# A change to a kernel

A Trainium2 kernel in raw Bass. Each change is traced through the code before it is run; then its result is given, and at the end why.

## The inputs

From the reference program:

~~~python
D_MODEL = 1024
BATCH = 1
SEQ = 512
DEPTH = 2
DEC_BATCH = 1
DEC_SEQ = 32
PAST_LEN = 128
CHUNK = 64
BAND_CHUNKS = 8
HEAD_DIM = 64
A_HEADS = 8
B_HEADS = 8
B_KEY_DIM = 64
B_VAL_DIM = 64
D_A = A_HEADS * HEAD_DIM
D_B = B_HEADS * B_KEY_DIM
AB_IN = 3 * D_A + 4 * D_B
REL_CLIP = 128
HGRN_BLOCK = 16
CONV_WIDTH = 3
N_GROUPS = 4
EXPERTS_PER_GROUP = 8
N_EXPERTS = N_GROUPS * EXPERTS_PER_GROUP
TOP_K_IN_GROUP = 2
D_EXPERT = 256
N_AB = (DEPTH + 1) // 2
N_C = DEPTH // 2
RMS_EPS = 1e-6
NEG_INF = -1e30
kernel_name = "chunk_band_hgrn2_shortconv_hmoe_step"
_drawn_inputs = setup_inputs
def setup_inputs(seed: int = 0) -> dict:
    key = jax.random.key(seed)
    ks = jax.random.split(key, 32)
    f32 = jnp.float32
    nrm = lambda k, shape, scale: jax.random.normal(k, shape, f32) * scale
    L_A = min(BAND_CHUNKS * CHUNK, PAST_LEN)
    return {
        "x_prompt": nrm(ks[0], (BATCH, SEQ, D_MODEL), 1.0),
        "x_sample": nrm(ks[1], (DEC_BATCH, DEC_SEQ, D_MODEL), 1.0),
        "cache_a_k": nrm(ks[2], (N_AB, DEC_BATCH, L_A, A_HEADS, HEAD_DIM), 1.0),
        "cache_a_v": nrm(ks[3], (N_AB, DEC_BATCH, L_A, A_HEADS, HEAD_DIM), 1.0),
        "state_hgrn": nrm(ks[4], (N_AB, DEC_BATCH, B_HEADS, B_KEY_DIM, B_VAL_DIM), 0.3),
        "state_conv": nrm(ks[5], (N_C, DEC_BATCH, CONV_WIDTH - 1, D_MODEL), 0.5),
        "norm_mix": 1.0 + nrm(ks[6], (DEPTH, D_MODEL), 0.01),
        "norm_ffn": 1.0 + nrm(ks[7], (DEPTH, D_MODEL), 0.01),
        "w_in_ab": nrm(ks[8], (N_AB, D_MODEL, AB_IN), D_MODEL ** -0.5),
        "w_out_ab": nrm(ks[9], (N_AB, D_A + D_B, D_MODEL), (D_A + D_B) ** -0.5),
        "q_norm": 1.0 + nrm(ks[10], (N_AB, HEAD_DIM), 0.01),
        "k_norm": 1.0 + nrm(ks[11], (N_AB, HEAD_DIM), 0.01),
        "rel_bias": nrm(ks[12], (N_AB, A_HEADS, 2 * REL_CLIP + 1), 0.1),
        "hgrn_lb_logits": nrm(ks[13], (N_AB + 1, D_B), 0.5),
        "hgrn_out_norm": 1.0 + nrm(ks[14], (N_AB, D_B), 0.01),
        "w_in_c": nrm(ks[15], (N_C, D_MODEL, 3 * D_MODEL), D_MODEL ** -0.5),
        "conv_w": nrm(ks[16], (N_C, CONV_WIDTH, D_MODEL), CONV_WIDTH ** -0.5),
        "w_out_c": nrm(ks[17], (N_C, D_MODEL, D_MODEL), D_MODEL ** -0.5),
        "w_group": nrm(ks[18], (DEPTH, D_MODEL, N_GROUPS), D_MODEL ** -0.5),
        "b_group": nrm(ks[19], (DEPTH, N_GROUPS), 0.01),
        "w_expert": nrm(ks[20], (DEPTH, D_MODEL, N_EXPERTS), D_MODEL ** -0.5),
        "b_expert": nrm(ks[21], (DEPTH, N_EXPERTS), 0.01),
        "w1": nrm(ks[22], (DEPTH, N_EXPERTS, D_MODEL, D_EXPERT), D_MODEL ** -0.5),
        "w3": nrm(ks[23], (DEPTH, N_EXPERTS, D_MODEL, D_EXPERT), D_MODEL ** -0.5),
        "w2": nrm(ks[24], (DEPTH, N_EXPERTS, D_EXPERT, D_MODEL), D_EXPERT ** -0.5),
    }
def setup_inputs(seed=0):
    import zlib
    import numpy as np
    out = dict(_drawn_inputs(seed))
    spreads = {}
    factors = {}
    for name, (base, spread) in spreads.items():
        noise = np.random.default_rng([zlib.crc32(name.encode()), seed]).standard_normal(out[name].shape)
        drawn = base * np.exp(spread * noise) if base else spread * noise
        out[name] = __import__('jax').numpy.asarray(drawn.astype(out[name].dtype))
    for name, factor in factors.items():
        out[name] = (out[name] * factor).astype(out[name].dtype)
    return out
~~~

## The kernel

This version passes the check below. Parts that the changes do not touch are left out, as marked.

~~~python
from contextlib import ExitStack
import numpy as np
import concourse.bass as bass
from concourse import mybir
F32 = mybir.dt.float32
F32R = mybir.dt.float32r
BF16 = mybir.dt.bfloat16
I32 = mybir.dt.int32
U32 = mybir.dt.uint32
ALU = mybir.AluOpType
ACT = mybir.ActivationFunctionType
AX = mybir.AxisListType
P = 128
D = 1024
KT = D // P
SEQ, DEC, PAST = 512, 32, 128
T = SEQ + DEC
NC = 5
ROWS = [128, 128, 128, 128, 32]
HALF = T // 2
NH, HD = 8, 64
DA = NH * HD
# ... lines 23 to 29 stand in the diff
DE = 256
CAP = 64
ROUNDS = -(-T // CAP)
NR = NG + NE
GROUPS = [4, 3, 5, 6, 0, 1, 2]
HG = DA // 2
UNITS = [NC, NC, 4, 4, 4, 4, 4, 4, NC, NC, NC, NC, NC, NC]
UNIT_END = [sum(UNITS[:n + 1]) for n in range(14)]
FIRST = [end - units for end, units in zip(UNIT_END, UNITS)]
MASKED = -1e30
DROP = 1100
SLOTS = [2, 3, 0, 1, 4, 5]
def hmoe_step(nc, x_prompt, x_sample, cache_a_k, cache_a_v, state_hgrn, state_conv, norm_mix, norm_ffn,
# ... lines 43 to 45 left out
    ctx = ExitStack()
    KB = 1024
    BASE = 16512
    def at(name, kb, shape, dt=F32):
        return nc.alloc_sbuf_tensor_at(name, shape, dt, offset=BASE + int(kb * KB))
    def sem(name):
        return ctx.enter_context(nc.semaphore(name))
    with ctx:
        H = at("H", 0, [P, NC, D])
        ident = at("ident", 20, [P, P])
        upper = at("upper", 20.5, [P, P])
        ones = at("ones", 21, [P, P])
        blk_mask = at("blk_mask", 22, [P, P])
# ... lines 59 to 61 left out
        def small(name, n, dt=F32):
            nonlocal sm
# ... lines 64 to 72 stand in the diff
        rev8 = small("rev8", EPG)
        epsc = small("epsc", 1)
# ... lines 75 to 85 left out
        hss = small("hss", 2 * NH)
        hms = small("hms", 2 * NH)
        hrs = small("hrs", 2 * NH)
# ... lines 89 to 95 stand in the diff
        cnt_i = small("cnt_i", 2, I32)
        assert sm <= 28, sm
        gmix = at("gmix", 28, [P, D])
        gffn = at("gffn", 32, [P, D])
        RING = 36
# ... lines 101 to 104 left out
        MISC = 169
# ... lines 106 to 110 left out
        HI = RING + 48
        q_tok = at("q_tok", HI, [P, NC, DA])
        k_tok = at("k_tok", HI + 10, [P, NC, DA])
        tab_rows = at("tab_rows", HI + 10, [12 + 3 * KT, P])
# ... lines 115 to 153 stand in the diff
        MOE = 180
        xr = [at(f"xr{i}", 28 + 4 * i, [P, D]) for i in range(2)]
# ... lines 156 to 173 left out
        earlier = at("earlier", MOE + 4.625, [P, 2, NC, NE])
# ... lines 175 to 187 left out
        u = at("u", MISC + 17, [P, UW])
        hc = [at(f"hc{i}", MISC + 21.5 + 1.25 * i, [P, HALF]) for i in range(2)]
# ... lines 190 to 196 stand in the diff
        tab_mm = sem("tab_mm"); rev_ok = sem("rev_ok")
        gmix_in = sem("gmix_in"); gffn_in = sem("gffn_in"); tab_in = sem("tab_in");
        pool_c = sem("pool_c"); const_ok = sem("const_ok")
# ... lines 200 to 202 left out
        dch = sem("dch"); ach = sem("ach")
# ... lines 204 to 206 left out
        z_mm = sem("z_mm"); z_free = [sem(f"z_free{b}") for b in range(4)]
        f_ok = sem("f_ok"); ln_ok = sem("ln_ok"); cum_ok = sem("cum_ok"); exp_ok = sem("exp_ok")
        hg_ok = sem("hg_ok")
        qsq_ok = sem("qsq_ok"); qms_ok = sem("qms_ok"); qrt_ok = sem("qrt_ok"); qk_ok = sem("qk_ok")
# ... lines 211 to 219 stand in the diff
        wo_in = [sem(f"wo_in{s}") for s in range(2)]
# ... lines 221 to 235 left out
        lbm_ok = sem("lbm_ok"); lbe_ok = sem("lbe_ok")
# ... lines 237 to 242 stand in the diff
            return l * len([j for j in range(NE) if SLOTS[j % 6] == s]) + e // 6 + 1
# ... lines 244 to 252 left out
        def bc(ap, shape):
            return ap.to_broadcast(shape)
        zeroed = []
        @block.sync
        def _(sp):
            def x_load(c):
                src = x_prompt[0, c * P:(c + 1) * P, :] if c < 4 else x_sample[0, :, :]
                sp.dma_start(H[0:ROWS[c], c, :], src).then_inc(rows_in[c], 16)
            def group_load(n, parts=1):
                first = GROUPS[n // 2] * DA + (n % 2) * HG
# ... lines 263 to 291 left out
            sp.wait_ge(z_mm, UNIT_END[-1])
            for a in range(4):
                sp.dma_start(bias[32 * a:32 * a + 32, :, :],
                             bass.AP(revs_dram.tensor, P - 1 - 32 * a, [[639, 32], [32 * 640, NH], [1, 512]])).then_inc(bias_in, 16)
# ... lines 296 to 312 stand in the diff
                for part, w in enumerate((w1, w3)):
# ... lines 314 to 334 left out
            def mixture(l):
# ... lines 336 to 366 left out
                both = y_dram[l].rearrange("(r b) d -> r (b d)", b=2)
                for c in range(NC):
                    for i in range(2):
                        first = i * T + c * P
# ... lines 371 to 406 left out
            for c in range(NC):
                sp.wait_ge(h_ok, 3 * NC + c + 1)
                dst = y_prompt[0, c * P:(c + 1) * P, :] if c < 4 else y_sample[0, :, :]
# ... lines 410 to 412 left out
        def _(pool):
            tie = Chain(pool, pool_c)
            def tri(t, view, pattern, base, mult, op, fill=0.0):
                tie(pool.affine_select(out=view, in_=view, compare_op=op, fill=fill, base=base, pattern=pattern,
                                       channel_multiplier=mult))
# ... lines 418 to 424 left out
            tri(upper, upper[:], [[1, P]], 0, -1, ALU.is_gt)
# ... lines 426 to 435 stand in the diff
            tie(pool.iota(rev8[:], [[-1, EPG]], base=EPG, channel_multiplier=0, allow_small_or_imprecise_dtypes=True))
# ... lines 437 to 450 left out
            for n in range(14):
# ... lines 452 to 478 stand in the diff
                    pool.indirect_dma_start(xr[i][:, :], None, x_dram[l][:, :], bass.IndirectOffsetOnAxis(ap=index.bitcast(U32), axis=0),
                                            bounds_check=T - 1, oob_is_err=False).then_inc(done, 16)
                def scatter(i, index, done):
                    pool.indirect_dma_start(y_dram[l][:, :], bass.IndirectOffsetOnAxis(ap=index.bitcast(U32), axis=0),
                                            ys[i][:, :], None, bounds_check=4 * T - 1, oob_is_err=False).then_inc(done, 16)
# ... lines 484 to 512 left out
        def _(pe):
# ... lines 514 to 531 left out
            def unit(n, a):
# ... lines 533 to 536 left out
                if 2 <= n < 8:
                    m, half = a // 2, a % 2
                    t = slice(half * HALF, (half + 1) * HALF)
                    out, cols = bank[u_ % 4][:, 0:HALF], slice(m * P, (m + 1) * P)
# ... lines 541 to 559 left out
            for c in range(NC):
# ... lines 561 to 564 left out
                if c == NC - 1:
                    pe.wait_ge(tab_in, 16 * 3)
                    rows = 12 + 3 * KT
                    pe.transpose(bank[4][:, 0:rows], tab_rows[:, :], ident[0:rows, 0:rows]).then_inc(tab_mm, 1)
# ... lines 569 to 659 stand in the diff
                    last = pe.transpose(bank[7][:, m * P:(m + 1) * P], kc[:, m * P:(m + 1) * P], ident[:])
                last.then_inc(kc_mm, 1)
            def scores(j):
                c, m = divmod(j, 4)
                n = ROWS[c]
                if j > 0:
                    pe.wait_ge(s_ok, 2 * j)
                if c == 4:
# ... lines 668 to 674 stand in the diff
                        pe.matmul(bank[par][0:DEC, 0:PAST], q, kcT[head, m, :], start=True, stop=True)
                        pe.matmul(bank[par][0:DEC, PAST:PAST + DEC], q, kT[head, m, SEQ:T], start=True, stop=True).then_inc(s_mm, 1)
# ... lines 677 to 688 left out
            def values(j):
                c, m = divmod(j, 4)
                n = ROWS[c]
                pe.wait_ge(pT_a, j + 1)
                pe.wait_ge(pT_d, j + 1)
                if m == 0 and c >= 2:
                    pe.wait_ge(zn_ok, c - 1)
                for b, (k0, nk) in enumerate(keys(c)):
                    v = va[:, b, :] if c < 4 else (vc[:, :], va[0:DEC, 4, :])[b]
                    for par in range(2):
# ... lines 699 to 702 left out
            def sums_along(c):
# ... lines 704 to 707 left out
                for par in range(2):
                    last = pe.matmul(bank[6][64 * par:64 * par + 64, :].rearrange("p (m t) -> p m t", m=4)[:, :, 0:n],
                                     ones[0:n, 0:64], dg[0:n, par, :, 0:n], start=True, stop=True)
                last.then_inc(rb_mm, 1)
# ... lines 712 to 717 stand in the diff
                    values(t - 2)
# ... lines 719 to 741 left out
            def mixture(l):
# ... lines 743 to 752 left out
                for c in range(NC):
                    p0, t0 = (0, c * P) if c < 2 else (64, (c - 2) * P)
# ... lines 755 to 863 left out
        def _(act):
# ... lines 865 to 906 left out
            act.activation(lbe[:], lbe[:], ACT.Exp).then_inc(lbe_ok, 1)
            for n in range(6):
                if n == 2:
# ... lines 910 to 918 stand in the diff
                    un = FIRST[n + 2] + b
                    m, half = 2 * (n % 2) + b // 2, b % 2
                    act.wait_ge(z_mm, un + 1)
                    act.activation(dst[:, m, half * HALF:(half + 1) * HALF], bank[un % 4][:, 0:HALF], fn).then_inc(z_free[un % 4], 1)
            for i in range(4 * NC):
# ... lines 924 to 927 left out
                act.wait_ge(z_mm, un + 1)
                if i >= 2:
                    act.wait_ge(qms_ok, i - 1)
                act.activation(qsq[i % 2][0:n, :], bank[un % 4][0:n, 0:HG], ACT.Square).then_inc(qsq_ok, 1)
# ... lines 932 to 937 stand in the diff
                    group_hi(13 + hh_)
                act.wait_ge(z_mm, un + 1)
# ... lines 940 to 962 stand in the diff
            def soft(i):
                c, n = i // NH, ROWS[i // NH]
                w = P * (c + 1) if c < 4 else PAST + DEC
                act.wait_ge(s_ok, i + 1)
# ... lines 967 to 981 left out
            for t in range(NP + 4):
# ... lines 983 to 998 left out
                    prob_copy(t - 1)
# ... lines 1000 to 1005 stand in the diff
                    act.activation(kcT[:], bank[7][:, :].rearrange("p (m t) -> p m t", m=4), ACT.Copy).then_inc(kc_ok, 1)
# ... lines 1007 to 1067 left out
        def _(dve):
# ... lines 1069 to 1128 left out
            dve.wait_ge(gffn_in, 16 * 3)
            tie(dve.tensor_scalar(qgain[:], qgain[:], HD ** -0.5, None, ALU.mult))
# ... lines 1131 to 1138 stand in the diff
                dve.tensor_scalar(fT[:, m, :], fT[:, m, :], lbs[:, m:m + 1], lb[:, m:m + 1], ALU.mult, ALU.add).then_inc(f_ok, 1)
            dve.wait_ge(f_ok, 4)
# ... lines 1141 to 1157 stand in the diff
                tie(dve.tensor_scalar(gateT[:, m, :], gateT[:, m, :], onorm[:, m:m + 1], None, ALU.mult))
            for i in range(4 * NC):
                un, c, n = 34 + i, i % NC, ROWS[i % NC]
                dst, gain = (q_tok, qgain) if i < 2 * NC else (k_tok, kgain)
# ... lines 1162 to 1169 left out
                dve.tensor_scalar(hms[0:n, sl], hss[0:n, sl], 1.0 / HD, EPS, ALU.mult, ALU.add).then_inc(qms_ok, 1)
                dve.wait_ge(qrt_ok, i + 1)
                tie(dve.reciprocal(hrs[0:n, sl], hms[0:n, sl]))
                dve.tensor_tensor(d, bank[un % 4][0:n, 0:HG].rearrange("p (h d) -> p h d", d=HD),
# ... lines 1174 to 1240 stand in the diff
            def score_max(i):
# ... lines 1242 to 1247 left out
                dve.tensor_tensor_reduce(out=sneg[i % 2][0:n, 0:w], in0=bank[i % 2][0:n, 0:w], in1=bias[0:n, h, b0:b0 + w],
                                         scale=-1.0, scalar=-MASKED, op0=ALU.add, op1=ALU.min,
# ... lines 1250 to 1275 left out
            def heads_lo(c):
                n = ROWS[c]
                dve.wait_ge(zAh_ok, c + 1)
                dve.tensor_tensor(zA_lo[:, :, c * P:c * P + n], zA[:, :, 0:n],
                                  zA_hi[:, :, c * P:c * P + n].bitcast(F32), ALU.subtract).then_inc(zA_ok, 1)
            for t in range(NP + 4):
# ... lines 1282 to 1287 stand in the diff
                    sums_diagonal(t // 4 - 1)
                if t == 3:
                    dve.wait_ge(z_hi, 1)
                    dve.tensor_tensor(zB_lo[:], zB[:], zB_hi[:].bitcast(F32), ALU.subtract).then_inc(z_lo, 1)
# ... lines 1292 to 1308 left out
            def route(l):
# ... lines 1310 to 1345 left out
                both = [P, 2, NC, NE]
# ... lines 1347 to 1492 left out
def kernel(**inputs):
# ... lines 1494 to 1499 left out
    for name in _INS:
        a = _np.ascontiguousarray(inputs[name])
        arrays[f"in_{name}_dram"] = a
        args.append(nc.dram_tensor(f"in_{name}_dram", a.shape, _mybir.dt.from_np(a.dtype), kind="ExternalInput").ap())
    for i, shape in enumerate(_OUTS):
        args.append(nc.dram_tensor(f"out_{i}_dram", shape, _mybir.dt.float32, kind="ExternalOutput").ap())
# ... lines 1506 to 1508 left out
~~~

## The check

Each version is built for the chip and then run in the instruction-level simulator with its race detector on. The run must end, and the outputs must be finite and agree with the reference within bounds. A version can fail by a data race, a semaphore race, a deadlock, NaN or inf, wrong values, a read of memory that it has not written, or a refusal by the build. The simulator fills memory that was never written with NaN and refuses most reads of bytes that still belong to an earlier tile.

## Change 1, to the kernel above

~~~diff
--- before.py
+++ after.py
@@ -23,7 +23,8 @@
 CH = 64
 REL = 128
 BLK = 16
-NBLK = T // BLK
+PAIR = 2 * BLK
+NPR = T // PAIR
 EPS = 1e-6
 NG, EPG = 4, 8
 NE = NG * EPG
@@ -64,9 +65,6 @@
             t = at(name, sm, [P, n], dt)
             sm += -(-n * 4 // 32) * 32 / KB
             return t
-        blk_sel = small("blk_sel", 4)
-        even = small("even", 1)
-        odd = small("odd", 1)
         frame_no = small("frame_no", NC)
         frame_ok = small("frame_ok", NC)
         rev4 = small("rev4", NG)
@@ -89,7 +87,7 @@
         rsum = small("rsum", NC * NH)
         rinv = small("rinv", 2 * NH)
         nmaxs = small("nmaxs", NC * NH)
-        dec = small("dec", 4 * NBLK)
+        dec = small("dec", 2 * 4 * NPR)
         biasr = small("biasr", NR)
         row_no = small("row_no", 2 * NC)
         cnt = small("cnt", 4)
@@ -115,39 +113,38 @@
         rel = at("rel", HI + 11, [NH, 2 * REL + 1])
         rev = at("rev", HI + 12.5, [NH, 640])
         kinT = at("kinT", HI + 20, [P, 4, T])
-        koutT = at("koutT", HI + 28.5, [P, 4, T])
+        cumT = at("cumT", HI + 28.5, [P, 4, T])
         qdecT = at("qdecT", HI + 37, [P, 4, T])
         fT = at("fT", 132, [P, 4, T])
         gateT = at("gateT", 140.5, [P, 4, T])
         kcT = at("kcT", 149, [P, 4, P])
         va = at("va", MISC, [P, NC, DA])
         vb = at("vb", MISC + 10, [P, NC, DA])
-        qT = at("qT", MISC + 20, [P, 4, T])
-        kT = at("kT", MISC + 28.5, [P, 4, T])
+        qT = at("qT", HI, [P, NC, 4, P])
+        kT = at("kT", HI + 28.5, [P, 4, T])
         bias = at("bias", 152, [P, NH, 512])
         zB = at("zB", 132, [P, 4, T])
         reset = at("reset", HI + 45.5, [P, T])
-        st = [at(f"st{i}", RING + 9 * i, [P, 9, 4, HD]) for i in range(2)]
-        kout = at("kout", MISC + 20, [P, 4, DA])
-        vx = [at(f"vx{i}", RING + 22 + 4 * i, [P, NH, 2, HD]) for i in range(2)]
-        am = [at(f"am{i}", RING + 30 + 4 * i, [P, 2, 4, P]) for i in range(2)]
-        ot = at("ot", RING + 38, [P, DA])
-        osq = at("osq", RING + 40, [P, DA])
-        dS = at("dS", RING + 42, [P, 4, HD])
-        sneg = [at(f"sneg{i}", HI + 2 * i, [P, 512]) for i in range(2)]
-        pr = [at(f"pr{i}", HI + 4 + 2 * i, [P, 512]) for i in range(2)]
-        prT = [at(f"prT{i}", HI + 8 + 2 * i, [P, 4, P]) for i in range(2)]
-        dg = at("dg", HI + 12, [P, 2, 4, P])
+        st = at("st", RING, [P, NPR + 2, 4, HD])
+        tmpS = at("tmpS", RING + 20, [P, 4, HD])
+        am = [at(f"am{i}", RING + 32 + 4 * i, [P, 2, 4, P]) for i in range(2)]
+        kr = [at(f"kr{i}", RING + 40 + 2 * i, [P, DA]) for i in range(2)]
+        ot = at("ot", RING + 44, [P, DA])
+        osq = at("osq", RING + 46, [P, DA])
+        sneg = [at(f"sneg{i}", MISC + 20 + 2 * i, [P, 512]) for i in range(2)]
+        pr = [at(f"pr{i}", MISC + 24 + 2 * i, [P, 512]) for i in range(2)]
+        prT = [at(f"prT{i}", MISC + 28 + 2 * i, [P, 4, P]) for i in range(2)]
+        dg = at("dg", MISC + 32, [P, 2, 4, P])
         rb = at("rb", 132, [P, 4, P])
         zA = at("zA", 134, [P, 4, P])
-        kc = at("kc", HI + 16, [P, DA])
-        vc = at("vc", HI + 18, [P, DA])
+        kc = at("kc", 140.5, [P, DA])
+        vc = at("vc", 142.5, [P, DA])
         qsq = [at(f"qsq{i}", 149 + i, [P, HG]) for i in range(2)]
         wo = [at(f"wo{s}", RING + 32 * s, [P, KT, 512]) for s in range(2)]
         wo_lo = [at(f"wo_lo{s}", RING + 32 * s, [P, KT, 512], F32R) for s in range(2)]
-        wo_hi = [at("wo_hi0", RING + 16, [P, KT, 512], F32R), at("wo_hi1", MISC + 20, [P, KT, 512], F32R)]
+        wo_hi = [at("wo_hi0", RING + 16, [P, KT, 512], F32R), at("wo_hi1", 152, [P, KT, 512], F32R)]
         zA_hi = at("zA_hi", HI + 20, [P, 4, T], F32R)
-        zB_hi = at("zB_hi", HI + 28.5, [P, 4, T], F32R)
+        zB_hi = at("zB_hi", HI + 10, [P, 4, T], F32R)
         zB_lo = at("zB_lo", HI + 37, [P, 4, T], F32R)
         zA_lo = at("zA_lo", MISC + 10, [P, 4, T], F32R)
         wr = at("wr", MISC + 36.5, [P, KT, NR])
@@ -190,7 +187,8 @@
         cv = at("cv", MISC + 24, [P, T])
         hist = at("hist", MISC + 26.25, [P, KT, 2])
         tails = at("tails", MISC + 26.5, [P, 2, KT, 2])
-        bank = [ctx.enter_context(nc.psum_tensor(f"bank{i}", [P, 512], F32)) for i in range(8)]
+        banks = ctx.enter_context(nc.psum_tensor("banks", [P, 8, 512], F32))
+        bank = [banks[:, i, :] for i in range(8)]
         revs_dram = nc.dram_tensor("rev_bias_copies", [NH, 32, 640], F32, kind="Internal").ap()
         x_dram = [nc.dram_tensor(f"x_rows{i}", [T, D], F32, kind="Internal").ap() for i in range(2)]
         y_dram = [nc.dram_tensor(f"y_rows{i}", [2 * T * 2, 512], F32, kind="Internal").ap() for i in range(2)]
@@ -211,9 +209,9 @@
         v_ok = sem("v_ok"); out_dma = sem("out_dma"); qkT_mm = sem("qkT_mm"); qkT_ok = sem("qkT_ok")
         rb_dma = sem("rb_dma"); bias_in = sem("bias_in");
         cache_in = sem("cache_in"); kc_mm = sem("kc_mm"); kc_ok = sem("kc_ok"); st_in = sem("st_in")
-        ko_mm = sem("ko_mm"); ko_ok = sem("ko_ok"); vx_ok = sem("vx_ok"); a_mm = sem("a_mm"); a_ok = sem("a_ok")
+        ko_mm = sem("ko_mm"); ko_ok = sem("ko_ok"); a_mm = sem("a_mm"); a_ok = sem("a_ok")
         u_mm = sem("u_mm"); st_ok = sem("st_ok"); o_mm = sem("o_mm"); osq_ok = sem("osq_ok"); hms_ok = sem("hms_ok")
-        os_ok = sem("os_ok"); zt_ok = sem("zt_ok"); zt_mm = sem("zt_mm"); orms_ok = sem("orms_ok"); zB_ok = sem("zB_ok")
+        zt_ok = sem("zt_ok"); zt_mm = sem("zt_mm"); orms_ok = sem("orms_ok"); zB_ok = sem("zB_ok")
         s_mm = sem("s_mm"); s_ok = sem("s_ok"); p_ok = sem("p_ok"); pT_mm = sem("pT_mm")
         pT_a = sem("pT_a"); pT_d = sem("pT_d"); pv_mm = sem("pv_mm"); dg_ok = sem("dg_ok"); rb_mm = sem("rb_mm"); rb_ok = sem("rb_ok"); zn_ok = sem("zn_ok")
         zAh_ok = sem("zAh_ok"); zA_ok = sem("zA_ok")
@@ -237,6 +235,11 @@
         woc_in = [sem(f"woc_in{s}") for s in range(2)]
         NXT = 2 * NC
         PAIRS = NE // 2
+        gated = banks[:, 2:4, 256:512]
+        def key_rows(c):
+            return bank[4 + c].rearrange("p (a n) -> p a n", a=2) if c < 2 else banks[:, 0:2, 256:512]
+        def state_of(g):
+            return g if g < NPR - 1 else NPR
         block = ctx.enter_context(nc.Block())
         def fetched(l, e):
             s = SLOTS[e % 6]
@@ -296,17 +299,15 @@
             sp.wait_ge(v_ok, 2 * NC)
             sp.dma_start(nv_p[0, 0].rearrange("(c p) h d -> p c (h d)", p=P), va[:, 0:4, :]).then_inc(out_dma, 16)
             sp.dma_start(nv_s[0, 0, PAST - DEC:].rearrange("t h d -> t (h d)"), va[0:DEC, 4, :]).then_inc(out_dma, 16)
-            sp.wait_ge(o_mm, 3)
+            sp.dma_start(st[:, NPR, :, :], state_hgrn[0, 0].rearrange("(a b) k v -> (b k) a v", b=2)).then_inc(st_in, 16)
             sp.wait_ge(st_ok, 4)
-            sp.dma_start(st[0][:, 0, :, :], state_hgrn[0, 0].rearrange("(a b) k v -> (b k) a v", b=2)).then_inc(st_in, 16)
-            sp.dma_start(nh_p[0, 0].rearrange("(a b) k v -> (b k) a v", b=2), st[1][:, 8, :, :]).then_inc(out_dma, 16)
+            sp.dma_start(nh_p[0, 0].rearrange("(a b) k v -> (b k) a v", b=2), st[:, NPR - 1, :, :]).then_inc(out_dma, 16)
             sp.wait_ge(st_ok, 5)
-            sp.dma_start(nh_s[0, 0].rearrange("(a b) k v -> (b k) a v", b=2), st[0][:, 2, :, :]).then_inc(out_dma, 16)
+            sp.dma_start(nh_s[0, 0].rearrange("(a b) k v -> (b k) a v", b=2), st[:, NPR + 1, :, :]).then_inc(out_dma, 16)
             sp.wait_ge(zB_ok, NC)
             sp.wait_ge(out_dma, 16 * 8)
             for s in range(2):
                 sp.dma_start(wo[s][:], w_out_ab[0, :, s * 512:(s + 1) * 512].rearrange("(k p) n -> p k n", p=P)).then_inc(wo_in[s], 16)
-            sp.wait_ge(qkT_mm, 2 * NC)
             sp.dma_start(kc[:], cache_a_k[0, 0].rearrange("t h d -> t (h d)")).then_inc(cache_in, 16)
             sp.dma_start(vc[:], cache_a_v[0, 0].rearrange("t h d -> t (h d)")).then_inc(cache_in, 16)
             def w13_load(l, e, s, done):
@@ -426,10 +427,10 @@
             tie(pool.memset(ones[:], 1.0))
             tie(pool.memset(blk_mask[:], 1.0))
             tri(blk_mask, blk_mask[:], [[1, P]], 0, -1, ALU.is_ge)
-            tri(blk_mask, blk_mask[:].rearrange("p (b t) -> p b t", t=BLK), [[-BLK, P // BLK], [0, BLK]], 0, 1, ALU.is_ge)
-            tie(pool.memset(blk_sel[:], 1.0))
-            tri(blk_sel, blk_sel[:], [[-32, 4]], 0, 1, ALU.is_ge)
-            tri(blk_sel, blk_sel[:], [[32, 4]], BLK - 1, -1, ALU.is_ge)
+            tri(blk_mask, blk_mask[:].rearrange("p (b t) -> p b t", t=PAIR), [[-PAIR, P // PAIR], [0, PAIR]], 0, 1, ALU.is_ge)
+            tie(pool.memset(vb[32:64, 4, :], 0.0))
+            tie(pool.memset(vb[64:128, 4, :], 0.0))
+            zeroed.append(tie.n)
             tie(pool.iota(slot_no[:], [[0, 2], [1, CAP]], base=0, channel_multiplier=0, allow_small_or_imprecise_dtypes=True))
             tie(pool.iota(frame_no[:], [[P, NC]], base=0, channel_multiplier=1, allow_small_or_imprecise_dtypes=True))
             tie(pool.iota(rev4[:], [[-1, NG]], base=NG, channel_multiplier=0, allow_small_or_imprecise_dtypes=True))
@@ -452,27 +453,11 @@
                 pool.wait_ge(w_hi, n + 1)
                 pool.tensor_tensor(wab_lo[n % 3][:], wab[n % 3][:], wab_hi[n % 3][:].bitcast(F32), ALU.subtract).then_inc(w_lo, 1)
             split.n = 14
-            pool.wait_ge(z_mm, UNIT_END[-1])
-            tie(pool.memset(kout[:], 0.0))
-            zeroed.append(tie.n)
-            for b in range(4):
-                pool.wait_ge(z_free[b], 16)
-            for c in range(NC):
-                n = ROWS[c]
-                v = vb[0:n, c, :].rearrange("p (h d) -> p h d", h=NH)
-                if c >= 2:
-                    pool.wait_ge(o_mm, c - 1)
-                if c == 4:
-                    tie(pool.memset(vx[0][32:64], 0.0))
-                    tie(pool.memset(vx[0][64:128], 0.0))
-                for i, own in enumerate((even, odd)):
-                    last = pool.tensor_tensor(vx[c % 2][0:n, :, i, :], v, bc(own[0:n, :].unsqueeze(2), [n, NH, HD]), ALU.mult)
-                last.then_inc(vx_ok, 1)
             pool.wait_ge(zB_ok, NC)
             for s in range(2):
                 pool.wait_ge(wo_in[s], 16)
                 if s == 1:
-                    pool.wait_ge(s_mm, NC * NH)
+                    pool.wait_ge(s_ok, NC * NH)
                 split([wo[s][:]], [wo_hi[s][:]], [wo_lo[s][:]])
             for l in range(2):
                 def fetch(i, index, done):
@@ -569,91 +554,103 @@
                 unit(0, c)
                 if c + 2 < NC:
                     norm_transpose(0, c + 2)
+            def rows_T(i):
+                kind, c = divmod(i, NC)
+                src = (q_tok, k_tok)[kind]
+                pe.wait_ge(qk_ok, 2 * NC * kind + NC + c + 1)
+                if i >= 2:
+                    pe.wait_ge(qkT_ok, i - 1)
+                for m in range(4):
+                    last = pe.transpose(bank[6 + i % 2][:, m * P:m * P + ROWS[c]], src[0:ROWS[c], c, m * P:(m + 1) * P],
+                                        ident[0:ROWS[c], 0:ROWS[c]])
+                last.then_inc(qkT_mm, 1)
+            def hgrn_keys(c):
+                if c == 0:
+                    pe.wait_ge(hg_ok, 2)
+                if c >= 2:
+                    pe.wait_ge(ko_ok, c)
+                for m in range(4):
+                    last = pe.transpose(key_rows(c)[0:ROWS[c], m // 2, m % 2 * P:(m % 2 + 1) * P], kinT[:, m, c * P:c * P + ROWS[c]], ident[:])
+                last.then_inc(ko_mm, 1)
+            def hgrn_products(c):
+                n, t0 = ROWS[c], c * P
+                if c < 2:
+                    pe.wait_ge(ko_ok, 2)
+                if c > 0:
+                    pe.wait_ge(a_ok, c)
+                for m in range(4):
+                    for par in range(2):
+                        head = slice(64 * par, 64 * par + 64)
+                        last = pe.matmul(bank[4 + par][0:n, m * P:m * P + n], kinT[head, m, t0:t0 + n],
+                                         qdecT[head, m, t0:t0 + n], start=True, stop=True)
+                last.then_inc(a_mm, 1)
+            def hgrn_updates(c):
+                pe.wait_ge(ko_ok, c + 1)
+                if c == 0:
+                    for b in range(4):
+                        pe.wait_ge(z_free[b], 16)
+                else:
+                    pe.wait_ge(st_ok, c)
+                for m in range(4):
+                    for r in range(ROWS[c] // PAIR):
+                        rows = slice(PAIR * r, PAIR * r + PAIR)
+                        for par in range(2):
+                            cols = slice((2 * m + par) * HD, (2 * m + par + 1) * HD)
+                            last = pe.matmul(bank[r][64 * par:64 * par + 64, m * HD:(m + 1) * HD], kr[c % 2][rows, cols],
+                                             vb[rows, c, cols], start=True, stop=True, tile_position=(PAIR * r, 64 * par))
+                last.then_inc(u_mm, 1)
+            def hgrn_out(c):
+                n, t0 = ROWS[c], c * P
+                if c == 0:
+                    pe.wait_ge(qkT_ok, 2 * NC)
+                    pe.wait_ge(pool_c, zeroed[1])
+                else:
+                    pe.wait_ge(zt_ok, c)
+                pe.wait_ge(a_ok, c + 1)
+                pe.wait_ge(st_ok, c + 1)
+                for m in range(4):
+                    out = [bank[6 + par][:, m * HD:(m + 1) * HD] for par in range(2)]
+                    for par in range(2):
+                        h = 2 * m + par
+                        last = pe.matmul(out[par][0:n, :], am[c % 2][:, par, m, 0:n], vb[:, c, h * HD:(h + 1) * HD], start=True, stop=False)
+                    for r in range(n // PAIR):
+                        if c == 0 and r == 0:
+                            continue
+                        for par in range(2):
+                            head = slice(64 * par, 64 * par + 64)
+                            last = pe.matmul(out[par][PAIR * r:PAIR * r + PAIR, :], qdecT[head, m, t0 + PAIR * r:t0 + PAIR * r + PAIR],
+                                             st[head, state_of(4 * c + r), m, :], start=False, stop=True)
+                last.then_inc(o_mm, 1)
+            def hgrn_T(c):
+                n = ROWS[c]
+                pe.wait_ge(zt_ok, c + 1)
+                if c > 0:
+                    pe.wait_ge(zB_ok, c)
+                for m in range(4):
+                    last = pe.transpose(gated[:, m // 2, m % 2 * P:m % 2 * P + n], ot[0:n, m * P:(m + 1) * P], ident[0:n, 0:n])
+                last.then_inc(zt_mm, 1)
             for n in range(1, 14):
                 pe.wait_ge(w_lo, n + 1)
                 for a in range(UNITS[n]):
                     unit(n, a)
-            def hgrn_keys(c):
-                if c == 0:
-                    pe.wait_ge(hg_ok, 3)
-                    for b in range(4):
-                        pe.wait_ge(z_free[b], 16)
-                else:
-                    pe.wait_ge(a_ok, 2 * c)
-                for m in range(4):
-                    last = pe.transpose(bank[1][0:ROWS[c], m * P:(m + 1) * P], koutT[:, m, c * P:c * P + ROWS[c]], ident[:])
-                last.then_inc(ko_mm, 1)
-            def hgrn_products(c):
-                n, t0 = ROWS[c], c * P
-                if c == 0:
-                    pe.wait_ge(pool_c, zeroed[1])
-                pe.wait_ge(ko_ok, c + 1)
-                for m in range(4):
-                    for par in range(2):
-                        head = slice(64 * par, 64 * par + 64)
-                        last = pe.matmul(bank[1 + par][0:n, m * P:m * P + n], kinT[head, m, t0:t0 + n],
-                                         qdecT[head, m, t0:t0 + n], start=True, stop=True)
-                last.then_inc(a_mm, 1)
-            def hgrn_updates(c):
-                n = ROWS[c]
-                pe.wait_ge(vx_ok, c + 1)
-                if c > 0:
-                    pe.wait_ge(st_ok, c)
-                for r in range(n // 32):
-                    for h in range(NH):
-                        last = pe.matmul(bank[3 + r][64 * (h % 2):64 * (h % 2) + 64, (h // 2) * P:(h // 2 + 1) * P],
-                                         kout[0:n, r, h * HD:(h + 1) * HD],
-                                         vx[c % 2][0:n, h, :, :].rearrange("p i v -> p (i v)"), start=True, stop=True)
-                last.then_inc(u_mm, 1)
-            def hgrn_out(c):
-                n, t0 = ROWS[c], c * P
-                outs = (bank[0], bank[7])
-                pe.wait_ge(a_ok, 2 * c + 2)
-                pe.wait_ge(st_ok, c + 1)
-                if c > 0:
-                    pe.wait_ge(zB_ok, c)
-                for m in range(4):
-                    for par in range(2):
-                        pe.matmul(outs[par][0:n, m * P:(m + 1) * P], am[c % 2][:, par, m, 0:n],
-                                  vx[c % 2][:, 2 * m + par, :, :].rearrange("p i v -> p (i v)"), start=True, stop=False)
-                    for r in range(n // 32):
-                        for par in range(2):
-                            head = slice(64 * par, 64 * par + 64)
-                            last = pe.matmul(outs[par][32 * r:32 * r + 32, m * P:(m + 1) * P].rearrange("p (i v) -> p i v", i=2),
-                                             qdecT[head, m, t0 + 32 * r:t0 + 32 * r + 32],
-                                             st[c % 2][head, 2 * r:2 * r + 2, m, :], start=False, stop=True)
-                last.then_inc(o_mm, 1)
-            def hgrn_T(c):
-                n = ROWS[c]
-                pe.wait_ge(zt_ok, c + 1)
-                for m in range(4):
-                    last = pe.transpose(bank[7][:, m * P:m * P + n], ot[0:n, m * P:(m + 1) * P], ident[0:n, 0:n])
-                last.then_inc(zt_mm, 1)
-            for c in range(2):
-                hgrn_keys(c)
-                hgrn_products(c)
-                hgrn_updates(c)
+                    if n >= 12:
+                        rows_T(NC * (n - 12) + a)
+                    if n == 12 and a in (2, 3):
+                        hgrn_keys(a - 2)
+                    if n == 13 and a in (0, 2):
+                        hgrn_products(a // 2)
+            hgrn_updates(0)
             for c in range(NC):
+                if c + 1 < NC:
+                    hgrn_updates(c + 1)
                 if c + 2 < NC:
                     hgrn_keys(c + 2)
                 hgrn_out(c)
+                if c > 0:
+                    hgrn_T(c - 1)
                 if c + 2 < NC:
                     hgrn_products(c + 2)
-                    hgrn_updates(c + 2)
-                hgrn_T(c)
-            for i in range(2 * NC):
-                c, src = i // 2, (q_tok, k_tok)[i % 2]
-                if i == 0:
-                    pe.wait_ge(qk_ok, 4 * NC)
-                    pe.wait_ge(zB_ok, NC)
-                if i >= 2:
-                    pe.wait_ge(qkT_ok, i - 1)
-                for m in range(4):
-                    last = pe.transpose(bank[4 + i % 2][:, m * P:m * P + ROWS[c]], src[0:ROWS[c], c, m * P:(m + 1) * P],
-                                        ident[0:ROWS[c], 0:ROWS[c]])
-                last.then_inc(qkT_mm, 1)
             NP = NC * NH // 2
-            pe.wait_ge(qkT_ok, 2 * NC)
             def cached_T():
                 pe.wait_ge(cache_in, 32)
                 for m in range(4):
@@ -668,7 +665,7 @@
                     pe.wait_ge(kc_ok, 1)
                 heads = [slice(64 * par, 64 * par + 64) for par in range(2)]
                 for par, head in enumerate(heads):
-                    q = qT[head, m, c * P:c * P + n]
+                    q = qT[head, c, m, 0:n]
                     if c < 4:
                         pe.matmul(bank[par][:, 0:P * (c + 1)], q, kT[head, m, 0:P * (c + 1)], start=True, stop=True).then_inc(s_mm, 1)
                     else:
@@ -712,6 +709,9 @@
             for t in range(NP + 2):
                 if t < NP:
                     scores(t)
+                if t == 0:
+                    hgrn_T(NC - 1)
+                    pe.wait_ge(zB_ok, NC)
                 if 1 <= t <= NP:
                     probs_T(t - 1)
                 if 2 <= t <= NP + 1:
@@ -910,9 +910,10 @@
                     act.wait_ge(f_ok, 5)
                     act.activation(fT[:], fT[:], ACT.Ln).then_inc(ln_ok, 1)
                 if n == 3:
-                    act.wait_ge(cum_ok, 4)
-                    act.activation(fT[:], koutT[:], ACT.Exp).then_inc(exp_ok, 1)
-                    act.activation(koutT[:], koutT[:], ACT.Exp, scale=-1.0).then_inc(exp_ok, 1)
+                    act.wait_ge(cum_ok, 6)
+                    act.activation(fT[:], cumT[:], ACT.Exp).then_inc(exp_ok, 1)
+                    act.activation(cumT[:], cumT[:], ACT.Exp, scale=-1.0).then_inc(exp_ok, 1)
+                    act.activation(dec[:], dec[:], ACT.Exp).then_inc(exp_ok, 1)
                 dst, fn = ((fT, ACT.Sigmoid), (qdecT, ACT.Silu), (gateT, ACT.Silu))[n // 2]
                 group_hi(n + 3)
                 for b in range(4):
@@ -932,6 +933,14 @@
                 act.wait_ge(qms_ok, i + 1)
                 sl = slice((i % 2) * NH, (i % 2) * NH + NH // 2)
                 act.activation(hms[0:n, sl], hms[0:n, sl], ACT.Sqrt).then_inc(qrt_ok, 1)
+            def hgrn_key_rows(c):
+                n = ROWS[c]
+                act.wait_ge(ko_mm, c + 1)
+                if c >= 2:
+                    act.wait_ge(u_mm, c - 1)
+                else:
+                    act.wait_ge(z_mm, UNIT_END[11])
+                act.activation(kr[c % 2][0:n, :].rearrange("p (a n) -> p a n", a=2), key_rows(c)[0:n, :, :], ACT.Copy).then_inc(ko_ok, 1)
             for i in range(2 * NC):
                 un, (hh_, c) = 54 + i, divmod(i, NC)
                 if c == 0:
@@ -940,23 +949,14 @@
                 act.activation(va[0:ROWS[c], c, hh_ * HG:(hh_ + 1) * HG], bank[un % 4][0:ROWS[c], 0:HG], ACT.Copy).then_inc(z_free[un % 4], 1)
                 act.wait_ge(z_free[un % 4], un // 4 + 1)
                 act.nop().then_inc(v_ok, 1)
-            def kout_rows(c):
-                act.wait_ge(ko_mm, c + 1)
-                if c == 0:
-                    act.wait_ge(pool_c, zeroed[1])
-                else:
-                    act.wait_ge(u_mm, c)
-                for r in range(ROWS[c] // 32):
-                    last = act.activation(kout[32 * r:32 * r + 32, r, :], bank[1][32 * r:32 * r + 32, :], ACT.Copy)
-                last.then_inc(ko_ok, 1)
-            kout_rows(0)
-            kout_rows(1)
+                if i in (2, 3):
+                    hgrn_key_rows(i - 2)
             for c in range(NC):
                 n = ROWS[c]
                 if c + 2 < NC:
-                    kout_rows(c + 2)
-                act.wait_ge(os_ok, c + 1)
-                act.activation(osq[0:n, :], ot[0:n, :], ACT.Square).then_inc(osq_ok, 1)
+                    hgrn_key_rows(c + 2)
+                act.wait_ge(o_mm, c + 1)
+                act.activation(osq[0:n, :].rearrange("p (q n) -> p q n", q=2), banks[0:n, 6:8, 0:256], ACT.Square).then_inc(osq_ok, 1)
                 act.wait_ge(hms_ok, c + 1)
                 act.activation(hms[0:n, 0:NH], hss[0:n, 0:NH], ACT.Sqrt, bias=epsc[0:n, 0:1], scale=1.0 / HD).then_inc(orms_ok, 1)
             NP = NC * NH // 2
@@ -1000,6 +1000,8 @@
                 if t < NP:
                     soft(2 * t + 1)
                 if t == 1:
+                    act.wait_ge(zB_ok, NC)
+                    act.wait_ge(out_dma, 16 * 8)
                     act.activation(zB_hi[:], zB[:], ACT.Copy).then_inc(z_hi, 1)
                 if t == 9:
                     act.wait_ge(kc_mm, 1)
@@ -1131,8 +1133,6 @@
             dve.wait_ge(const_ok, 1)
             tie(dve.tensor_scalar(row_no[:, 0:NC], frame_no[:], -float(DROP), None, ALU.add))
             tie(dve.tensor_scalar(row_no[:, NC:2 * NC], frame_no[:], float(T - DROP), None, ALU.add))
-            tie(dve.tensor_reduce(even[:], blk_sel[:], AX.X, ALU.add))
-            tie(dve.tensor_scalar(odd[:], even[:], -1.0, 1.0, ALU.mult, ALU.add))
             for b in range(4):
                 dve.wait_ge(z_free[b], freed(UNIT_END[3] - 1, b))
             for m in range(4):
@@ -1141,17 +1141,22 @@
             dve.tensor_scalar(kinT[:], fT[:], -1.0, 1.0, ALU.mult, ALU.add).then_inc(f_ok, 1)
             dve.wait_ge(ln_ok, 1)
             for m in range(4):
-                dve.tensor_tensor_scan(koutT[:, m, :], reset[:], fT[:, m, :], 0.0, ALU.mult, ALU.add).then_inc(cum_ok, 1)
-            dve.wait_ge(exp_ok, 2)
+                dve.tensor_tensor_scan(cumT[:, m, :], reset[:], fT[:, m, :], 0.0, ALU.mult, ALU.add).then_inc(cum_ok, 1)
+            dve.wait_ge(cum_ok, 4)
+            after = dec[:, 0:4 * NPR].rearrange("p (m g) -> p m g", m=4)
+            within = dec[:, 4 * NPR:8 * NPR]
+            tie(dve.tensor_copy(after, cumT[:, :, PAIR - 1::PAIR]))
+            tie(dve.tensor_copy(within.rearrange("p (m g) -> p m g", m=4), cumT[:, :, BLK - 1::PAIR]))
+            dve.tensor_tensor(after[:, :, 0:NPR - 2], after[:, :, 0:NPR - 2], within.rearrange("p (m g) -> p m g", m=4)[:, :, 1:NPR - 1],
+                              ALU.add).then_inc(cum_ok, 1)
+            first = cumT[:].rearrange("p m (g b t) -> p (m g) b t", b=2, t=BLK)[:, :, 0, :]
+            dve.tensor_tensor(first, first, bc(within.unsqueeze(2), [P, 4 * NPR, BLK]), ALU.subtract).then_inc(cum_ok, 1)
+            dve.wait_ge(exp_ok, 3)
             dve.wait_ge(f_ok, 5)
-            tie(dve.tensor_copy(dec[:].rearrange("p (m b) -> p m b", m=4), fT[:, :, BLK - 1::BLK]))
-            dve.tensor_tensor(kinT[:], kinT[:], koutT[:], ALU.mult).then_inc(hg_ok, 1)
+            dve.tensor_tensor(kinT[:], kinT[:], cumT[:], ALU.mult).then_inc(hg_ok, 1)
             for b in range(4):
                 dve.wait_ge(z_free[b], freed(UNIT_END[5] - 1, b))
             dve.tensor_tensor(qdecT[:], qdecT[:], fT[:], ALU.mult).then_inc(hg_ok, 1)
-            dve.wait_ge(hg_ok, 2)
-            dve.tensor_tensor(koutT[:].rearrange("p m (b t) -> p (m b) t", t=BLK), kinT[:].rearrange("p m (b t) -> p (m b) t", t=BLK),
-                              bc(dec[:].unsqueeze(2), [P, 4 * NBLK, BLK]), ALU.mult).then_inc(hg_ok, 1)
             for b in range(4):
                 dve.wait_ge(z_free[b], freed(UNIT_END[7] - 1, b))
             for m in range(4):
@@ -1174,67 +1179,75 @@
                                   bc(hrs[0:n, sl].unsqueeze(2), four), ALU.mult).then_inc(z_free[un % 4], 1)
                 dve.wait_ge(z_free[un % 4], un // 4 + 1)
                 dve.tensor_tensor(d, d, bc(gain[0:n, :].unsqueeze(1), four), ALU.mult).then_inc(qk_ok, 1)
-            dve.wait_ge(z_mm, UNIT_END[-1])
-            tie(dve.memset(st[0][:, 0, :, :], 0.0))
-            def hgrn_prepare(c):
+            def rows_T(i):
+                kind, c = divmod(i, NC)
+                src = bank[6 + i % 2][:, :].rearrange("p (m t) -> p m t", m=4)[:, :, 0:ROWS[c]]
+                dst = kT[:, :, c * P:c * P + ROWS[c]] if kind else qT[:, c, :, 0:ROWS[c]]
+                dve.wait_ge(qkT_mm, i + 1)
+                dve.tensor_copy(dst, src).then_inc(qkT_ok, 1)
+            def hgrn_mask(c):
                 n = ROWS[c]
                 if c >= 2:
                     dve.wait_ge(o_mm, c - 1)
                 dve.wait_ge(a_mm, c + 1)
-                for par in range(2):
-                    dve.tensor_tensor(am[c % 2][0:n, par, :, 0:n], bank[1 + par][0:n, :].rearrange("p (m t) -> p m t", m=4)[:, :, 0:n],
-                                      bc(blk_mask[0:n, 0:n].unsqueeze(1), [n, 4, n]), ALU.mult).then_inc(a_ok, 1)
+                dve.copy_predicated(am[c % 2][0:n, :, :, 0:n].rearrange("p q m t -> p (q m) t"),
+                                    bc(blk_mask[0:n, 0:n].bitcast(U32).unsqueeze(1), [n, NH, n]),
+                                    banks[0:n, 4:6, :].rearrange("p q (m t) -> p (q m) t", m=4)[:, :, 0:n]).then_inc(a_ok, 1)
             def hgrn_chain(c):
-                n = ROWS[c]
                 dve.wait_ge(u_mm, c + 1)
                 if c == 4:
                     dve.wait_ge(st_in, 16)
-                for b in range(n // BLK):
-                    t = dec[:].rearrange("p (m b) -> p m b", m=4)[:, :, 8 * c + b:8 * c + b + 1]
-                    upd = bank[3 + b // 2][:, :].rearrange("p (m i v) -> p m i v", m=4, i=2)[:, :, b % 2, :]
-                    tie(dve.tensor_tensor(dS[:], st[c % 2][:, b, :, :], bc(t, [P, 4, HD]), ALU.mult))
-                    tie(dve.tensor_tensor(st[c % 2][:, b + 1, :, :], upd, dS[:], ALU.add))
-                if c < 3:
-                    if c >= 1:
-                        dve.wait_ge(o_mm, c)
-                    tie(dve.tensor_copy(st[(c + 1) % 2][:, 0, :, :], st[c % 2][:, 8, :, :]))
+                    t = dec[:, 4 * NPR:8 * NPR].rearrange("p (m g) -> p m g", m=4)[:, :, NPR - 1:NPR]
+                    tie(dve.tensor_tensor(st[:, NPR, :, :], st[:, NPR, :, :], bc(t, [P, 4, HD]), ALU.mult))
+                for r in range(ROWS[c] // PAIR):
+                    g = 4 * c + r
+                    t = dec[:, 0:4 * NPR].rearrange("p (m g) -> p m g", m=4)[:, :, g:g + 1]
+                    upd = bank[r][:, 0:4 * HD].rearrange("p (m v) -> p m v", m=4)
+                    if g > 0:
+                        tie(dve.tensor_tensor(tmpS[:], upd, st[:, state_of(g), :, :], ALU.add))
+                        upd = tmpS[:]
+                    tie(dve.tensor_tensor(st[:, state_of(g) + 1, :, :], upd, bc(t, [P, 4, HD]), ALU.mult))
                 dve.nop().then_inc(st_ok, 1)
-            def hgrn_select(c):
+            def hgrn_sums(c):
                 n = ROWS[c]
-                dve.wait_ge(o_mm, c + 1)
-                o4 = ot[0:n, :].rearrange("p (m q v) -> p m q v", m=4, q=2)
-                for par, b in enumerate((bank[0], bank[7])):
-                    both = b[0:n, :].rearrange("p (m i v) -> p m i v", m=4, i=2)
-                    tie(dve.tensor_scalar(o4[:, :, par, :], both[:, :, 0, :], even[0:n, :], None, ALU.mult))
-                    tie(dve.scalar_tensor_tensor(o4[:, :, par, :], both[:, :, 1, :], odd[0:n, :], o4[:, :, par, :], ALU.mult, ALU.add))
-                dve.nop().then_inc(os_ok, 1)
+                dve.wait_ge(osq_ok, c + 1)
+                dve.tensor_reduce(hss[0:n, 0:NH], osq[0:n, :].rearrange("p (h v) -> p h v", h=NH), AX.X, ALU.add).then_inc(hms_ok, 1)
             def hgrn_norm(c):
                 n = ROWS[c]
-                o3 = ot[0:n, :].rearrange("p (h v) -> p h v", h=NH)
-                dve.wait_ge(osq_ok, c + 1)
-                dve.tensor_reduce(hss[0:n, 0:NH], osq[0:n, :].rearrange("p (h v) -> p h v", h=NH), AX.X, ALU.add).then_inc(hms_ok, 1)
                 dve.wait_ge(orms_ok, c + 1)
                 tie(dve.reciprocal(hrs[0:n, 0:NH], hms[0:n, 0:NH]))
-                dve.tensor_tensor(o3, o3, bc(hrs[0:n, 0:NH].unsqueeze(2), [n, NH, HD]), ALU.mult).then_inc(zt_ok, 1)
+                if c > 0:
+                    dve.wait_ge(zt_mm, c)
+                dve.tensor_tensor(ot[0:n, :].rearrange("p (m q v) -> p q m v", m=4, q=2),
+                                  banks[0:n, 6:8, 0:256].rearrange("p q (m v) -> p q m v", m=4),
+                                  bc(hrs[0:n, 0:NH].rearrange("p (q m) -> p q m", q=2).unsqueeze(3), [n, 2, 4, HD]), ALU.mult).then_inc(zt_ok, 1)
+            def hgrn_gate(c):
+                n = ROWS[c]
+                t = slice(c * P, c * P + n)
                 dve.wait_ge(zt_mm, c + 1)
-                dve.tensor_tensor(zB[:, :, c * P:c * P + n], bank[7][:, :].rearrange("p (m t) -> p m t", m=4)[:, :, 0:n],
-                                  gateT[:, :, c * P:c * P + n], ALU.mult).then_inc(zB_ok, 1)
-            hgrn_prepare(0)
+                dve.tensor_tensor(zB[:, :, t].rearrange("p (a b) t -> p a b t", a=2),
+                                  gated.rearrange("p a (b t) -> p a b t", b=2)[:, :, :, 0:n],
+                                  gateT[:, :, t].rearrange("p (a b) t -> p a b t", a=2), ALU.mult).then_inc(zB_ok, 1)
+            for i in range(NC):
+                rows_T(i)
+            dve.wait_ge(z_mm, UNIT_END[11])
+            for i in range(2):
+                tie(dve.memset(am[i][:], 0.0))
+            for i in range(NC):
+                rows_T(NC + i)
+                if i in (0, 2):
+                    hgrn_mask(i // 2)
+            dve.wait_ge(z_mm, UNIT_END[-1])
             hgrn_chain(0)
-            hgrn_prepare(1)
             for c in range(NC):
                 if c + 1 < NC:
                     hgrn_chain(c + 1)
-                hgrn_select(c)
+                hgrn_sums(c)
                 if c + 2 < NC:
-                    hgrn_prepare(c + 2)
+                    hgrn_mask(c + 2)
                 hgrn_norm(c)
-            for i in range(2 * NC):
-                c = i // 2
-                t = slice(c * P, c * P + ROWS[c])
-                src = bank[4 + i % 2][:, :].rearrange("p (m t) -> p m t", m=4)[:, :, 0:ROWS[c]]
-                dve.wait_ge(qkT_mm, i + 1)
-                dve.tensor_copy((qT, kT)[i % 2][:, :, t], src).then_inc(qkT_ok, 1)
+                if c > 0:
+                    hgrn_gate(c - 1)
             dve.wait_ge(bias_in, 16 * 4)
             tie(dve.memset(bias[0:CH, :, 512 - CH:512], MASKED))
             NP = NC * NH // 2
@@ -1282,6 +1295,8 @@
                 if t < NP:
                     score_max(2 * t)
                     score_max(2 * t + 1)
+                if t == 0:
+                    hgrn_gate(NC - 1)
                 if 1 <= t <= NP:
                     prob_copy(t - 1)
                 if t >= 4 and t % 4 == 0:
~~~

### Trace

1. The diff, hunk by hunk.
- Constants: `NBLK` becomes `PAIR = 32`, `NPR = 17`.
- Small tiles: `blk_sel`, `even`, `odd` go; `dec` is `2*4*17 = 136` floats, as before (`4*34`).
- Layout: `cumT` replaces `koutT`. `qT`, `kT`, `st`, `am`, `kr`, `ot`, `osq`, `sneg`, `pr`, `prT`, `dg`, `kc`, `vc`, `wo_hi1` and `zB_hi` move; `vx`, `kout`, `dS` go.
- PSUM: one tensor `banks`, with `bank[i]` as views of it.
- Semaphores: `vx_ok` and `os_ok` go.
- Helpers: `gated` is banks 2-3, columns 256:512; `key_rows(c)` is bank 4+c for c<2, else banks 0-1, columns 256:512.
- SP: state load and stores use the new `st`; the wait on `qkT_mm` goes.
- Pool: mask by 32, zero rows of `vb`, no `vx`; the `wo` split waits on `s_ok`.
- PE, ACT, DVE: the HGRN section is rewritten, `rows_T` is interleaved with groups 12 and 13, and the last gate moves to t = 0.

2. Space. `st` is 19*4*64*4 = 19456 B, RING+0..19; `tmpS` is 20..21, `am` 32..40, `kr` 40..44, `ot` 44..46, `osq` 46..48. They are disjoint and end at `HI = RING + 48`. `qT` is 10 KB at HI, exactly over `q_tok`. `zB_hi` is HI+10..18.5, below `zA_hi` at HI+20. `sneg` through `dg` run MISC+20..36, below `wr` at 36.5.

3. Does `qT` destroy unread `q_tok`? Both have a 2 KB chunk stride. `rows_T(c)` on PE transposes all four blocks of chunk c, and DVE waits `qkT_mm >= i+1` before the copy. Only chunk c is overwritten, after its own reads.

4. Decay arithmetic. The scan is assumed to restart every 16, as before; the line filling `reset` is left out. `within` takes columns 15, 47, ..., 527 (17 values) and `after` takes 31, ..., 543. The first halves lose `within`, so exponents are relative to the pair's midpoint. State g+1 is (state g + update)*exp(after[g] + within[g+1]) for g = 0..14. At g = 15 only `after` applies, giving the plain final state at index 16 = `NPR - 1`. The sample state at 17 is first multiplied by within[16], then the result lands at 18. Both output DMAs match. ACT waits `cum_ok >= 6`: four scans plus two adjustments, all from DVE.

5. Mask and leftovers. `am` is zeroed after `z_mm >= 54`, then `copy_predicated` writes only within 32-blocks. For c = 4, `am[0]` rows 32..127, columns 0:32 keep zeros, since those are off-block. The matching `vb` rows are zeroed by Pool, and PE waits `zeroed[1]`. The other append is in left-out lines, so its position relative to the new one is not shown.

6. Deadlock in the interleaving? PE at n=12 does `rows_T(0..4)`, with `rows_T(2)` needing `qkT_ok >= 1`. DVE reaches its copies after units 34..53, all issued before n=12. `products(0)` needs `ko_ok >= 2`; ACT issues these at i = 2 and 3, and PE issued the key transposes after units a=2 and a=3. `products(1)` needs `a_ok >= 1`; DVE masks after its `rows_T(5)`, which PE issued earlier. No cycle.

7. Tail. SP and ACT (t = 1) wait `zB_ok >= 5`. DVE does `score_max(0)` and `(1)`, fed by PE `scores(0)`, then `hgrn_gate(4)`, fed by `hgrn_T(4)` placed right after `scores(0)`. `kc` over `gateT` is loaded after `zB_ok >= 5`. `wo_hi1` over `bias` waits for all 40 `s_ok`. These hold.

8. Row tiles in `hgrn_updates`: row tile r writes only bank r, and par selects the output partitions. No two row tiles share a bank. In `hgrn_out`, par 0 and par 1 use banks 6 and 7, so groups stay separate; each m finishes before the next start.

9. Normalisation. `osq` has heads in (q m) order, and `hrs` is read as (q m), so the order matches. The next `hgrn_out` waits `zt_ok`, after ACT and DVE have read banks 6 and 7.

10. Are banks 0 and 1 ever touched by two engines at once? Take c = 0 of the main loop. PE issues `hgrn_updates(1)`: waits `ko_ok >= 2` and `st_ok >= 1`, writes banks 0..3 columns 0:256, raises `u_mm` to 2. DVE then starts `hgrn_chain(1)` on `u_mm >= 2` and reads `bank[0]`, then `bank[1]`, columns 0:256. PE's next work is `hgrn_keys(2)`. Its only wait is `ko_ok >= 2`, already met. It transposes into `banks[:, 0:2, 256:512]`, all 128 partitions. Nothing orders it against the chain; `st_ok >= 2` is next waited for in `hgrn_updates(2)`, later on PE.

11. The bytes are disjoint, but the bank and quadrants are the same. The Trainium skill's PSUM page says a TensorE write and a VectorE read in one bank and quadrant collide even on disjoint columns, and that guards must be by bank, not by address. The timing overlaps naturally: the same event releases both sides.

12. The pattern repeats. ACT's `hgrn_key_rows(2)` reads banks 0-1 while DVE may still be in `hgrn_chain(1)`. `hgrn_T(0)` writes banks 2-3 columns 256:512 at loop c=1, where `hgrn_chain(2)` may be reading `bank[2]`, though `hgrn_out(1)` waits only for `st_ok >= 2`. DVE `hgrn_gate(0)` reads banks 2-3 while PE `hgrn_updates(3)` needs only `st_ok >= 3`, posted before that gate.

13. Does the replaced code share banks so? There, key rows used bank 1 with a wait on `a_ok`, updates used banks 3..6 and outputs 0 and 7, each handed over by a semaphore. The sharing is new.

14. Weighing. Values, layout, counts and waits agree on the printed lines. The fault is the unordered PE transposes of `hgrn_keys(2)` against DVE's `hgrn_chain(1)` in banks 0 and 1. If the detector judged by bytes alone the version would likely pass, as the column halves never overlap. The forecast is a PSUM bank conflict.

Verdict before the run: it fails with a data race (chance of passing: 46 in 100).

### Result

The version failed with a data race.

~~~text
PsumBankConflict: PSUM bank conflict (core 0): DVE READ(banks) and the earlier PE WRITE(banks) both use PSUM bank 0, partitions 0-31, and nothing orders them: the earlier instruction is PE instruction #1707 and engine DVE is only synchronized with PE instructions through #1705.
Prior Instruction I-3306 :  PE Matmult out=[dt.float32@banks_set+384:[[4096, 128], [1, 128]]] in=[dt.float32@ident_50_set:[[128, 128], [1, 128]], dt.float32@kinT_114_set+800:[[2176, 128], [1, 128]]] start_tensor_calc=True stop_tensor_calc=True is_transpose=True tile_size=(128, 128) tile_position=(0, 0) 
Current Instruction I-9042 : DVE TensorTensor wait:S[u_mm]>=2 out=[dt.float32@tmpS_128_set:[[256, 128], [1, 256]]] in=[dt.float32@banks_set:[[4096, 128], [1, 256]], dt.float32@st_127_set+1024:[[4864, 128], [1, 256]]] op=AluOpType.add  update:S[dch]++1
~~~

## Trying a fix

Step 10 found it: the write at `banks_set+384` is a transpose of `hgrn_keys(2)`, and the `tmpS` add is `hgrn_chain(1)`, after `u_mm>=2`. A wait on `st_ok` orders keys, key-row reads and gated transposes; step 12's gate needs `zB_ok` before `hgrn_updates(3)`.

~~~diff
--- before.py
+++ after.py
@@ -570,4 +570,5 @@
                 if c >= 2:
                     pe.wait_ge(ko_ok, c)
+                    pe.wait_ge(st_ok, c)
                 for m in range(4):
                     last = pe.transpose(key_rows(c)[0:ROWS[c], m // 2, m % 2 * P:(m % 2 + 1) * P], kinT[:, m, c * P:c * P + ROWS[c]], ident[:])
@@ -592,4 +593,6 @@
                 else:
                     pe.wait_ge(st_ok, c)
+                    if c >= 3:
+                        pe.wait_ge(zB_ok, c - 2)
                 for m in range(4):
                     for r in range(ROWS[c] // PAIR):
~~~

`hgrn_keys(c)` now follows `hgrn_chain(c - 1)`, whose updates PE has already issued, and `ko_mm` carries that order to ACT. `hgrn_T(0)` and `hgrn_T(1)` inherit it. The last chain reads bank 0 only. The `zB_ok` count comes from a gate whose transposes precede the wait, so no cycle appears. The remaining risk is a conflict in the later attention part or left-out lines that the first stop hid. Chance of passing: 76 in 100.

The patched version stopped with an error in the simulator.

~~~text
RuntimeError: I-3322: start=True matmul into banks clears the has_written bits of its PSUM bank on partitions 0-127 while an accumulation group is still open there (no stop=True yet): that group's next start=False matmul would overwrite its partial sums instead of accumulating
~~~

### A second try, on top of the first

The bank conflict is gone, and a second fault that it hid now shows: a `start=True` matmul meets an open group. In `hgrn_out(0)` the `am` matmuls of m = 0 open groups in banks 6 and 7 on 128 partitions with `stop=False`. Change 1 skips r = 0, since the first state is zero, so the `stop=True` matmuls reach only partitions 32-127, and 0-31 stay open. Counting on from I-3306, with waits numbered and one added, I-3322 is the first matmul of m = 1, over partitions 0-127. Every other chunk closes all its rows. The r = 0 matmul must run for rows 0-31 to be closed with these matmuls as written, yet slot 0 of `st` is never written. Zeroing it before `hgrn_chain(0)`, as the replaced code did, supplies a finite operand, and `st_ok` already orders it before PE.

~~~diff
--- before.py
+++ after.py
@@ -618,6 +618,4 @@
                         last = pe.matmul(out[par][0:n, :], am[c % 2][:, par, m, 0:n], vb[:, c, h * HD:(h + 1) * HD], start=True, stop=False)
                     for r in range(n // PAIR):
-                        if c == 0 and r == 0:
-                            continue
                         for par in range(2):
                             head = slice(64 * par, 64 * par + 64)
@@ -1242,4 +1240,5 @@
                     hgrn_mask(i // 2)
             dve.wait_ge(z_mm, UNIT_END[-1])
+            tie(dve.memset(st[:, 0, :, :], 0.0))
             hgrn_chain(0)
             for c in range(NC):
~~~

All four 32-row parts of chunk 0 now end with `stop=True`, so no group is open when m = 1 starts. Adding a product with a zero state leaves the sums alone. The memset follows `z_mm` at `UNIT_END[-1]`, when the weights under slot 0 have been used, and writes a slot that no chain result takes. The attention part and the tail have still not been reached, so a third hidden fault remains possible. Chance of passing: 77 in 100.

The patched version passed the check.

Both reports are gone in the simulator, with data races and values checked; the patched version was not run on a chip. The first try puts order between accesses that a chip would let collide. The second only satisfies the checker: it adds a product with zeros, and by the PSUM page's rules the sums would hold without it, so "The r = 0 matmul must run" is not true of the chip, and for the check that matmul is only one way to close those rows. It gives up the overlap of later key transposes with the preceding chain, and the skip of the zero-state product. The `zB_ok` wait is more order than `hgrn_updates(4)` needs, since it writes bank 0 only, and no run tested that hunk alone. That the weights under slot 0 were used by then rests on left-out lines.

## Why change 1 failed

The rule that decides the first fault is that a PSUM bank is guarded by bank and 32-partition quadrant, not by bytes. It stands on the Trainium skill's PSUM page, and the checker applies it too. Before the change, key rows, updates and outputs used banks apart from one another; bank 1 also held products and bank 7 the transposed outputs, handed over by semaphores.

The second rule is the checker's, for matmuls issued as these are: a group opened with `stop=False` must be closed on every partition on which another `start=True` matmul clears the bits of that bank. The old code ran the product with a zeroed first state, which closed partitions 0 to 31.

For the first fault a chip would be harmed when the accesses overlap: the page measured error status 1004 and wrong read data for such pairs. For the second, the page says that setting `last_mm` has no observable effect, and no later matmul adds to those rows of m = 0, so by its rules the sums would hold. This kernel on a chip is not run.

The trace in hindsight. The forecast was right. Steps 10 and 11 decided it.

Step 8's "each m finishes before the next start" is false for c = 0: `if c == 0 and r == 0: continue` leaves output partitions 0 to 31 with only the `stop=False` matmul. The first try's run shows that the checker objects. Step 14's "counts and waits agree" missed this second fault. Its sentence that with a detector judging by bytes alone "the version would likely pass" is false too: the open group is reported by another check, which stopped the first try once the bank conflict was gone. Step 1 lists `kr` among the tiles that move, but `kr` is new, as is `tmpS`; nothing in the verdict rests on this.

The further conflicts of step 12, in banks 0-1 and 2-3, are real by the printed waits but were not run by themselves. The patched version orders each of them. Steps 4 and 5 leaned on left-out lines for `reset` and for the other `zeroed` append. The failing result did not settle the values; the patched version, which leaves the decay and mask arithmetic as the change wrote it, passed with values in bounds.

To carry over. When a change packs two uses into different column halves of one PSUM bank, list each engine's accesses by bank and 32-partition quadrant, and find an order through semaphore waits for every cross-engine pair on the same bank and quadrant, even where no byte is shared. When it skips a matmul of an accumulation group, check that the rest still close every partition that the group opened before a `start=True` matmul clears bits there; for matmuls issued as these are, the simulator asks for this even where no later matmul adds to those rows.
